# A change to a kernel

A Trainium2 kernel in raw Bass. Each change is traced through the code before it is run; then its result is given, and at the end why.

## The inputs

From the reference program:

~~~python
D_MODEL = 1024
BATCH = 1
SEQ = 512
DEPTH = 1
DEC_BATCH = 1
DEC_SEQ = 64
PAST_LEN = 256
CHUNK = 64
POOL_WIDTH = D_MODEL // 2
POOL_WINDOWS = (2, 4, 8, 16)
N_POOL_GROUPS = len(POOL_WINDOWS)
POOL_GROUP = POOL_WIDTH // N_POOL_GROUPS
POOL_HIST = max(POOL_WINDOWS) - 1
N_HEADS = 4
HEAD_DIM = D_MODEL // (4 * N_HEADS)
V_DIM = 2 * HEAD_DIM
QK_WIDTH = N_HEADS * 2 * HEAD_DIM
ATTN_WIDTH = N_HEADS * V_DIM
PROJ_WIDTH = POOL_WIDTH + 2 * QK_WIDTH + ATTN_WIDTH
MIX_WIDTH = POOL_WIDTH + ATTN_WIDTH
ATTN_SCALE = HEAD_DIM ** -0.5
Q_BLOCK = 128
NEG_INF = -1e30
N_GROUPS = 4
EXPERTS_PER_GROUP = 4
N_EXPERTS = N_GROUPS * EXPERTS_PER_GROUP
TOP_K = 2
D_EXPERT = 256
EPS = 1e-6
kernel_name = "hymba_pool_diffattn_hiermoe_stream_step"
_drawn_inputs = setup_inputs
def setup_inputs(seed: int = 0) -> dict:
    key = jax.random.key(seed)
    ks = jax.random.split(key, 24)
    f32 = jnp.float32
    nrm = lambda k, shape, s: jax.random.normal(k, shape, f32) * s
    return {
        "x_prompt": nrm(ks[0], (BATCH, SEQ, D_MODEL), 1.0),
        "x_sample": nrm(ks[1], (DEC_BATCH, DEC_SEQ, D_MODEL), 1.0),
        "cache_k": nrm(ks[2], (DEPTH, DEC_BATCH, PAST_LEN, N_HEADS, 2 * HEAD_DIM), 1.0),
        "cache_v": nrm(ks[3], (DEPTH, DEC_BATCH, PAST_LEN, N_HEADS, V_DIM), 1.0),
        "state_pool": nrm(ks[4], (DEPTH, DEC_BATCH, POOL_HIST, POOL_WIDTH), 1.0),
        "g_mix": 1.0 + nrm(ks[5], (DEPTH, D_MODEL), 0.05),
        "w_in": nrm(ks[6], (DEPTH, D_MODEL, PROJ_WIDTH), D_MODEL ** -0.5),
        "w_pool": nrm(ks[7], (DEPTH, N_POOL_GROUPS, POOL_GROUP, POOL_GROUP), POOL_GROUP ** -0.5),
        "pool_scale": 1.0 + nrm(ks[8], (DEPTH, POOL_WIDTH), 0.1),
        "lam_q1": nrm(ks[9], (DEPTH, HEAD_DIM), 0.1),
        "lam_k1": nrm(ks[10], (DEPTH, HEAD_DIM), 0.1),
        "lam_q2": nrm(ks[11], (DEPTH, HEAD_DIM), 0.1),
        "lam_k2": nrm(ks[12], (DEPTH, HEAD_DIM), 0.1),
        "g_subln": 1.0 + nrm(ks[13], (DEPTH, V_DIM), 0.05),
        "w_out": nrm(ks[14], (DEPTH, MIX_WIDTH, D_MODEL), MIX_WIDTH ** -0.5),
        "g_ffn": 1.0 + nrm(ks[15], (DEPTH, D_MODEL), 0.05),
        "w_group": nrm(ks[16], (DEPTH, D_MODEL, N_GROUPS), D_MODEL ** -0.5),
        "b_group": nrm(ks[17], (DEPTH, N_GROUPS), 0.01),
        "w_erouter": nrm(ks[18], (DEPTH, D_MODEL, N_EXPERTS), D_MODEL ** -0.5),
        "b_erouter": nrm(ks[19], (DEPTH, N_EXPERTS), 0.01),
        "w_gate": nrm(ks[20], (DEPTH, N_EXPERTS, D_MODEL, D_EXPERT), D_MODEL ** -0.5),
        "w_up": nrm(ks[21], (DEPTH, N_EXPERTS, D_MODEL, D_EXPERT), D_MODEL ** -0.5),
        "w_down": nrm(ks[22], (DEPTH, N_EXPERTS, D_EXPERT, D_MODEL), D_EXPERT ** -0.5),
        "g_final": 1.0 + nrm(ks[23], (D_MODEL,), 0.05),
    }
def setup_inputs(seed=0):
    import zlib
    import numpy as np
    out = dict(_drawn_inputs(seed))
    spreads = {}
    factors = {'lam_q1': 3.596,
     'lam_k1': 7.303,
     'b_group': 12.313,
     'b_erouter': 8.0,
     'lam_q2': 3.439,
     'lam_k2': 8.0}
    for name, (base, spread) in spreads.items():
        noise = np.random.default_rng([zlib.crc32(name.encode()), seed]).standard_normal(out[name].shape)
        drawn = base * np.exp(spread * noise) if base else spread * noise
        out[name] = __import__('jax').numpy.asarray(drawn.astype(out[name].dtype))
    for name, factor in factors.items():
        out[name] = (out[name] * factor).astype(out[name].dtype)
    return out
~~~

## The kernel

This version passes the check below. Parts that the changes do not touch are left out, as marked.

~~~python
import math
from contextlib import ExitStack
import numpy as np
import concourse.bass as bass
from concourse import mybir
F32 = mybir.dt.float32
F32R = mybir.dt.float32r
BF16 = mybir.dt.bfloat16
I32 = mybir.dt.int32
ALU = mybir.AluOpType
ACT = mybir.ActivationFunctionType
X = mybir.AxisListType.X
DS = bass.ds
P = 128
D = 1024
KC = D // P
N_PROMPT, N_SAMPLE = 512, 64
T = N_PROMPT + N_SAMPLE
NT = 5
PT = N_PROMPT // P
# ... lines 21 to 32 left out
G, EPG = 4, 4
E = G * EPG
FE = 256
FC = FE // P
NL = G + E
# ... lines 38 to 53 left out
def rows(t):
    return P if t < PT else N_SAMPLE
def build(nc, x_prompt, x_sample, cache_k, cache_v, state_pool, g_mix, w_in, w_pool, pool_scale,
# ... lines 57 to 60 left out
    with ctx:
# ... lines 62 to 78 left out
        vp_v = v_prompt.rearrange("a b (t p) h d -> (a b t) p (h d)", p=P)
        ks_v = k_sample.rearrange("a b s h d -> (a b s) (h d)")
        vs_v = v_sample.rearrange("a b s h d -> (a b s) (h d)")
        yp_v = y_prompt.rearrange("a (t p) d -> (a t) p d", p=P)
        ys_v = y_sample.rearrange("a s d -> (a s) d")
        wg_v = w_gate.rearrange("a e (p k) f -> (a e) p (k f)", k=KC)
        wu_v = w_up.rearrange("a e (p k) f -> (a e) p (k f)", k=KC)
        wd_v = w_down.rearrange("a e (c p) n -> (a e) p c n", p=P)
        h2_dram = nc.dram_tensor("h2_rows", (T, D), F32, kind="Internal").ap()
        y_dram = nc.dram_tensor("expert_rows", (NSLOT, D), F32, kind="Internal").ap()
        region_a, region_a_r = sb_both("region_a", [P, 12800])
        region_w, region_w_r = sb_both("region_w", [P, 8192])
        hT_hi, hT_lo = (region_a_r[:, b * 4608:(b + 1) * 4608].rearrange("p (k t) -> p k t", k=KC) for b in range(2))
        w_in_sb = [region_w[:, b * 4096:(b + 1) * 4096].rearrange("p (k n) -> p k n", k=KC) for b in range(2)]
        w_in_lo = [region_w_r[:, b * 4096:(b + 1) * 4096].rearrange("p (k n) -> p k n", k=KC) for b in range(2)]
        w_out_sb = region_w[:, :].rearrange("p (f n) -> p f n", f=KC)
        w_out_lo = region_w_r[:, :].rearrange("p (f n) -> p f n", f=KC)
        ring0, ring0_r = sb_both("ring0", [P, 6144])
        ring = [ring0[:, :], region_a[:, 0:6144], region_a[:, 6144:12288], region_w[:, 0:6144]]
        wg_sb = [r[:, 0:WB].rearrange("p (k f) -> p k f", k=KC) for r in ring]
        wu_sb = [r[:, WB:2 * WB].rearrange("p (k f) -> p k f", k=KC) for r in ring]
        wd_sb = [r[:, 2 * WB:3 * WB].rearrange("p (c n) -> p c n", c=FC) for r in ring]
        region_q = sb("region_q", [P, 5632])
        qT = region_q[:, 0:2304].rearrange("p (h t) -> p h t", h=H)
        kT = region_q[:, 2304:4608].rearrange("p (h t) -> p h t", h=H)
        kcT = region_q[:, 4608:5632].rearrange("p (h t) -> p h t", h=H)
        x2 = region_q[:, 0:NT * D].rearrange("p (t d) -> p t d", t=NT)
        mix, mix_r = sb_both("mix", [P, KC * T])
        mixT = mix[:, :].rearrange("p (k t) -> p k t", k=KC)
        mix_hi = mix_r[:, :].rearrange("p (k t) -> p k t", k=KC)
        w_in_hi = [a.rearrange("p (k n) -> p k n", k=KC) for a in (ring0_r[:, 0:4096], mix_r[:, 0:4096])]
        region_v = sb("region_v", [P, 3584])
        v_pr = region_v[:, 0:2048].rearrange("p (t n) -> p t n", t=PT)
# ... lines 112 to 118 stand in the diff
        k_st = region_a[:, 9216:9216 + NT * PW].rearrange("p (t n) -> p t n", t=NT)
        state_out = region_k[0:HIST, 0:1024].rearrange("p (b n) -> p b n", b=2)
        mix_lo = [region_a_r[:, 11520:11520 + T], region_a_r[:, 11520 + T:11520 + 2 * T], region_a_r[:, 8192:8192 + T],
                  region_k_r[:, 1024:1024 + T], *(region_a_r[:, 9216 + h * T:9216 + (h + 1) * T] for h in range(H))]
        mix_lo_heads = region_a_r[:, 9216:9216 + H * T].rearrange("p (h t) -> p h t", h=H)
        region_p, region_p_r = sb_both("region_p", [P, 2048])
        prob = region_p[:, :].rearrange("p (b c k) -> p b c k", b=2, c=2)
        xT = region_p[:, :].rearrange("p (b k s) -> p b k s", b=2, k=KC)
        region_t = sb("region_t", [P, 1536])
        aT = region_t[:, 0:1024].rearrange("p (b k) -> p b k", b=2)
        otok = region_t[:, 1024:1536]
        gact = region_t[:, 0:512].rearrange("p (b c s) -> p b c s", b=2, c=FC)
        heT = region_t[:, 512:1024].rearrange("p (b c s) -> p b c s", b=2, c=FC)
        region_x, region_x_r = sb_both("region_x", [P, 4096])
        xraw = region_x[:, 0:2048].rearrange("p (b d) -> p b d", b=2)
        xn = region_x[:, 2048:4096].rearrange("p (b d) -> p b d", b=2)
        EXT = HIST + N_PROMPT + HIST + N_SAMPLE
        S0 = 2 * HIST + N_PROMPT
        uext = region_x[:, 0:2 * EXT].rearrange("p (b t) -> p b t", b=2)
        usum = region_x[:, 2 * EXT:4 * EXT].rearrange("p (b t) -> p b t", b=2)
        w_pool_sb = region_x[:, 4 * EXT:4 * EXT + 512].rearrange("p (g e) -> p g e", g=H)
        xg = region_x[:, 0:2048].rearrange("p (b d) -> p b d", b=2)
        yst = region_x[:, 2048:4096].rearrange("p (b d) -> p b d", b=2)
        slot_to_token = region_x[:, D:D + NT * P].rearrange("p (t s) -> p t s", t=NT)
        w_hi_extra = sb("w_hi_extra", [P, D], F32R)
        w_out_hi = [region_p_r[:, 0:D], region_p_r[:, D:2 * D], region_x_r[:, 0:D], region_x_r[:, D:2 * D], ring0_r[:, 4096:5120], ring0_r[:, 5120:6144],
                    region_x_r[:, 3072:4096], w_hi_extra[:, :]]
        y1 = [mix[:, t * D:(t + 1) * D] for t in range(PT)] + [region_v[:, 2048:3072]]
        y2 = [region_w[:, 6144:7168], region_w[:, 7168:8192]] + [ring0[:, t * D:(t + 1) * D] for t in range(3)]
        gfin = region_k[:, 0:D]
        ident = sb("ident", [P, P])
        iota_row = sb("iota_row", [P, P])
        tri = sb("tri", [P, P], BF16)
# ... lines 152 to 156 left out
        wr = sb("wr", [P, KC, NL])
        bias = sb("bias", [P, NL])
# ... lines 159 to 167 left out
        rs = sb("rs", [P, 3, NT])
# ... lines 169 to 202 left out
        lg = rt(NT, NL)
# ... lines 204 to 221 left out
        ps = ctx.enter_context(nc.psum_tensor("ps", [P, 8, 512], F32))
# ... lines 223 to 294 left out
        x2_ready = sem("x2_ready")
        x2_squared = sem("x2_squared")
        h2n_ready = sem("h2n_ready")
        h2_stored = sems("h2_stored", 2)
        h2_transposed = sem("h2_transposed")
        h2T_dve = sem("h2T_dve")
        h2T_act = sem("h2T_act")
        router_done = sem("router_done")
# ... lines 303 to 365 left out
        def _(sp):
            def load_x(t):
                src = xp[t] if t < PT else xs
                sp.dma_start(xraw[0:rows(t), t % 2, :], src).then_inc(x_loaded[t % 2], 16)
            def load_w_in(j):
                b, buf = IN_ORDER[j], 1 - j % 2
                if j == 2:
                    for part, loaded in ((0, w_in_loaded[1]), (1, w_q_loaded)):
                        cols = slice(part * PW // 2, (part + 1) * PW // 2)
# ... lines 375 to 377 left out
                for k in range(0, KC, 2 if j == 0 else KC):
                    ks = slice(k, k + (2 if j == 0 else KC))
# ... lines 380 to 419 left out
            def load_w_out(half):
                f = slice(half * H, (half + 1) * H)
# ... lines 422 to 425 left out
            sp.dma_start(wr[:, :, 0:G], w_group.rearrange("a (p k) g -> (a p) k g", k=KC)).then_inc(consts_loaded, 16)
            sp.dma_start(wr[:, :, G:NL], w_erouter.rearrange("a (p k) g -> (a p) k g", k=KC)).then_inc(consts_loaded, 16)
            sp.dma_start(bias[:, 0:G], b_group.to_broadcast([P, G])).then_inc(consts_loaded, 16)
            sp.dma_start(bias[:, G:NL], b_erouter.to_broadcast([P, E])).then_inc(consts_loaded, 16)
# ... lines 430 to 435 left out
            for t in range(NT):
                src = xp[t] if t < PT else xs
                sp.dma_start(x2[0:rows(t), t, :], src).then_inc(xres_loaded[t], 16)
# ... lines 439 to 442 left out
            sp.wait_ge(h2_stored[0], 48)
            sp.wait_ge(h2_stored[1], 32)
# ... lines 445 to 450 left out
            sp.dma_start(gfin, g_final.rearrange("(a d) -> a d", a=1).to_broadcast([P, D])).then_inc(gfin_loaded, 16)
# ... lines 452 to 465 left out
            for i in range(E - RING, E - 1):
                store_rows(i, i % 2, slice(i * P, (i + 1) * P))
# ... lines 468 to 478 left out
            for t in range(NT):
# ... lines 480 to 483 left out
                sp.dma_start(yp_v[t] if t < PT else ys_v, y2[t][0:rows(t), :]).then_inc(out_stored, 16)
            sp.wait_ge(out_stored, 16 * NT)
        @block.gpsimd
        def _(pool):
            made = [0]
            def step(ins):
                made[0] += 1
                ins.then_inc(pool_step, 1)
                pool.wait_ge(pool_step, made[0])
# ... lines 493 to 519 left out
            for t in range(NT):
                pool.wait_ge(v_evac, t + 1)
                dst = vp_v[t] if t < PT else vs_v
                src = v_pr[:, t, :] if t < PT else v_sa[0:N_SAMPLE, 2, :]
                pool.dma_start(dst, src).then_inc(v_stored, 16)
            for t in range(NT):
                pool.wait_ge(ktok_evac, t + 1)
                pool.dma_start(kp_v[t] if t < PT else ks_v, k_st[0:rows(t), t, :]).then_inc(k_stored, 16)
            pool.wait_ge(lam_made, 1)
            pool.partition_broadcast(neglam[:, :], lam_t[0:1, 6:7]).then_inc(lam_spread, 1)
            for g in range(H):
# ... lines 531 to 534 left out
                src, shift = uext[:, g % 2, :], 1
                for lev in range(g + 1):
                    dst = usum[:, lev % 2, :]
                    lo = 2 * shift - 1
                    ins = pool.tensor_tensor(dst[:, lo:EXT], src[:, lo:EXT], src[:, lo - shift:EXT - shift], ALU.add)
                    step(ins)
                    src, shift = dst, 2 * shift
# ... lines 542 to 550 left out
            for t in range(NT):
                pool.wait_ge(h2n_ready, t + 1)
                pool.dma_start(h2_dram[t * P:t * P + rows(t), :], h2n[0:rows(t), t % 2, :]).then_inc(h2_stored[t % 2], 16)
# ... lines 554 to 556 left out
            pool.wait_ge(h2_stored[0], 48)
            pool.wait_ge(h2_stored[1], 32)
# ... lines 559 to 590 left out
            for j, t in enumerate(POOL_TILES):
                n = rows(t)
                pool.wait_ge(weighted, j + 1)
                step(pool.tensor_tensor(y1[t][0:n, :], y1[t][0:n, :], y2[t][0:n, :], ALU.add))
                pool.tensor_tensor(y1[t][0:n, :], y1[t][0:n, :], x2[0:n, t, :], ALU.add).then_inc(combined_by_pool, 1)
# ... lines 596 to 603 left out
        def _(pe):
            def transpose_x(t):
# ... lines 606 to 611 left out
                src = xn[0:n, t % 2, :].rearrange("p (q k) -> p k q", k=KC)
                for k in range(KC):
                    o = ps[:, 2 * (t % 2) + k // 4, (k % 4) * P:(k % 4) * P + n]
                    ins = pe.transpose(o, src[:, k, :], ident[0:n, 0:n])
# ... lines 616 to 633 left out
            def project_columns(bank, buf, k, c, half):
                t, c = slice(half * HALF, (half + 1) * HALF), slice(c * P, (c + 1) * P)
# ... lines 636 to 687 left out
            def scores(n):
# ... lines 689 to 692 left out
                for c in range(2):
                    r = slice(c * HD, (c + 1) * HD)
                    q = qT[r, h, t * P:t * P + rows(t)]
                    if t < PT:
                        ins = pe.matmul(ps[:, b + c, 0:(t + 1) * P], q, kT[r, h, 0:(t + 1) * P], start=True, stop=True)
                    else:
                        pe.matmul(ps[0:N_SAMPLE, b + c, 0:PAST], q, kcT[r, h, :], start=True, stop=True)
                        ins = pe.matmul(ps[0:N_SAMPLE, b + c, PAST:PAST + N_SAMPLE], q, kT[r, h, N_PROMPT:T],
                                        start=True, stop=True)
                ins.then_inc(scores_full, 1)
            def key_tiles(t):
                return [(k, P) for k in range(t + 1)] if t < PT else [(0, P), (1, P), (2, N_SAMPLE)]
# ... lines 705 to 714 left out
            def weighted_values(n):
# ... lines 716 to 723 left out
                for k, keys in tiles:
                    v = (v_pr if t < PT else v_sa)[0:keys, k, h * VD:(h + 1) * VD]
# ... lines 726 to 769 left out
            pe.wait_ge(aT_evac, UNITS)
            pe.wait_ge(w_pool_loaded, 32)
            for g in range(H):
                pe.wait_ge(diff_ready, g + 1)
                pe.matmul(ps[:, g, :], w_pool_sb[:, g, :], mixT[:, g, 0:N_PROMPT], start=True, stop=True).then_inc(pool_full, 1)
                ins = pe.matmul(ps[:, 4, g * N_SAMPLE:(g + 1) * N_SAMPLE], w_pool_sb[:, g, :],
                                mixT[:, g, N_PROMPT:T], start=True, stop=True)
            ins.then_inc(pool_full, 1)
            pe.wait_ge(u_evac_act, 2 * H)
            pe.wait_ge(oT_evac, NT - 1)
            for b in range(2):
                for g in range(H):
                    ins = pe.transpose(ps[0:HIST, 6 + b, g * P:(g + 1) * P], ustate[:, b, g, :], ident[:, :])
            ins.then_inc(state_full, 1)
            def project_out(t, half, features):
                n = rows(t)
                for f in features:
                    if t == 0 and half == 0:
                        pe.wait_ge(*((w_out_lo_by_pool, f - H + 1) if f >= H else (w_out_lo_ready, f + 1)))
                    if f == H and half == 0:
                        pe.wait_ge(oT_evac, t + 1)
                        if t >= 2:
                            pe.wait_ge(x2_ready, 2 * (t - 1))
                    if t == 0 and half == 0:
                        pe.wait_ge(pool_evac, 2 if f >= H else H)
                    if t == 1 and half == 0 and f == H:
                        pe.wait_ge(pool_evac, H)
                    if f < H and t == 0 and half == 0:
                        pe.wait_ge(pool_evac_sample, 1)
                    h = slice(half * 512, (half + 1) * 512)
                    ins = three_passes(ps[0:n, 2 * (t % 2) + half, :],
                                       mix_hi[:, f, t * P:t * P + n], mix_lo[f][:, t * P:t * P + n],
                                       w_out_hi[f][:, h], w_out_lo[:, f, h], f == H, f == H - 1)
                if features[-1] == H - 1:
# ... lines 804 to 816 stand in the diff
            def router_logits(t, chunks=range(KC)):
                pe.wait_ge(h2T_dve, t + 1)
                pe.wait_ge(h2T_act, t + 1)
                if t == 0:
                    pe.wait_ge(wr_scaled, 1)
# ... lines 822 to 828 stand in the diff
            heads, pools = range(H, 2 * H), range(H)
            for f in (heads, pools):
                for t in range(2):
                    project_out(t, 0, f)
                    project_out(t, 1, f)
                    if t == 1 and f is heads:
                        transpose_o(NT - 1)
            transpose_h2(0)
            for t in range(2, NT):
                project_out(t, 0, (*heads, *pools))
                router_logits(t - 2)
                project_out(t, 1, (*heads, *pools))
                transpose_h2(t - 1)
            router_logits(NT - 2, range(KC - 1))
            transpose_h2(NT - 1)
            router_logits(NT - 2, range(KC - 1, KC))
            router_logits(NT - 1)
            pe.wait_ge(mask_ready, 1)
            pe.matmul(ps[:, 5, 0:(NT + 1) * E], tri[:, :], msum_b.rearrange("p t e -> p (t e)"), start=True, stop=False)
            for t in range(NT):
                ins = pe.matmul(ps[:, 5, (t + 1) * E:(NT + 1) * E].rearrange("p (t e) -> p t e", e=E), ones[:, :],
                                msum_b[:, t, :].unsqueeze(1).to_broadcast([P, NT - t, E]), start=False, stop=(t == NT - 1))
            ins.then_inc(rank_full, 1)
            def slot_tokens(b, signal):
                for t in range(NT):
                    ins = pe.matmul(ps[:, 6 + b, 0:2], onehot_all[:, b, t, :], tokv[:, t, :], start=(t == 0), stop=(t == NT - 1))
                ins.then_inc(signal, 1)
            def transpose_rows(b, signal):
                src = xg[:, b, :].rearrange("p (q k) -> p k q", k=KC)
                for k in range(KC):
                    ins = pe.transpose(ps[:, k // 4, (k % 4) * P:(k % 4 + 1) * P], src[:, k, :], ident[:, :])
                ins.then_inc(signal, 1)
            def gate_up(slot, b, gate_signal, up_signal):
# ... lines 862 to 877 left out
            pe.wait_ge(x2_ready, NT)
# ... lines 879 to 909 left out
            with pe.If(n_ov > 0):
                with pe.Fori(0, MAXOV) as j:
                    with pe.If(j < n_ov):
                        pe.wait_ge(ov_onehot, j + 1)
                        for c in range(2):
                            for t in range(NT):
                                ins = pe.matmul(ps[:, 6, 0:2], onehot_all[:, c, t, :], tokv[:, t, :],
# ... lines 917 to 943 left out
        def _(act):
# ... lines 945 to 951 left out
            def row_root(t):
                n = rows(t)
                act.activation(rs[0:n, 0, t:t + 1], ss[0:n, t:t + 1], ACT.Sqrt, scale=1.0 / D,
                               bias=eps_col[0:n, 0:1]).then_inc(root_ready, 1)
# ... lines 956 to 958 left out
            def scale_x(t):
                n = rows(t)
                act.wait_ge(x_scale_ready, t + 1)
                act.activation(xn[0:n, t % 2, :], xraw[0:n, t % 2, :], ACT.Copy, scale=rs[0:n, 0, t:t + 1]).then_inc(xn_ready, 1)
# ... lines 963 to 970 left out
            def v_out(t):
                n = rows(t)
                act.wait_ge(v_full, t + 1)
                dst = v_pr[:, t, :] if t < PT else v_sa[0:N_SAMPLE, 2, :]
                act.copy(dst, ps[0:n, 4 + t % 2, :]).then_inc(v_evac, 1)
            def w_in_his(j, chunks=None):
                buf = 1 - j % 2
                for c in chunks or range(KC if j == 0 else H):
                    part = (slice(None), c, slice(None)) if j == 0 else (slice(None), slice(None), slice(c * P, (c + 1) * P))
# ... lines 980 to 1035 left out
            def exps(n):
                t, h = divmod(n, H)
                m, w = rows(t), (t + 1) * P if t < PT else PAST + N_SAMPLE
# ... lines 1039 to 1041 left out
                for c in range(2):
                    ins = act.activation(prob[0:m, n % 2, c, 0:w], ps[0:m, 2 * (n % 2) + c, 0:w], ACT.Exp,
                                         bias=negm[0:m, n % 2, c:c + 1], scale=-1.0,
                                         accum_out=psums[0:m, t, h, c:c + 1])
                ins.then_inc(exp_done, 1)
            def aT_out(n):
# ... lines 1048 to 1051 left out
                if t < PT:
                    w = (t + 1) * P
                    act.copy(aT[:, n % 2, 0:w], ps[:, 4, 0:w]).then_inc(aT_evac, 1)
                else:
                    two = lambda a: a.rearrange("p (k q) -> p k q", k=2)[:, :, 0:N_SAMPLE]
                    act.copy(two(aT[:, n % 2, 0:2 * P]), two(ps[:, 4, 0:2 * P]))
                    act.copy(aT[0:N_SAMPLE, n % 2, 2 * P:2 * P + N_SAMPLE],
                             ps[0:N_SAMPLE, 4, 2 * P:2 * P + N_SAMPLE]).then_inc(aT_evac, 1)
# ... lines 1060 to 1067 left out
                ins.then_inc(o_squared, 1)
            def u_out(blk):
                g, half = divmod(blk, 2)
                u = uext[:, g % 2, :]
                act.wait_ge(u_full, blk + 1)
                if half == 0:
                    if g >= 2:
                        act.wait_ge(u_summed, g - 1)
                        act.wait_ge(diff_ready, g - 1)
                    elif g == 0:
                        act.wait_ge(xn_ready, NT)
                    act.copy(u[:, HIST:HIST + T // 2], ps[:, 6, 0:T // 2]).then_inc(u_evac_act, 1)
                else:
                    n = N_PROMPT - T // 2
                    act.copy(u[:, HIST + T // 2:HIST + N_PROMPT], ps[:, 6, 0:n])
                    act.copy(u[:, S0:EXT], ps[:, 6, n:T // 2]).then_inc(u_evac_act, 1)
            exps(0)
            for n in range(UNITS):
                if n % 2 == 0 and 2 <= n <= 4 * H:
                    u_out(n // 2 - 1)
                if n + 1 < UNITS:
                    exps(n + 1)
                if n % H == 1 and n >= H:
                    o_squares(n // H - 1)
                aT_out(n)
                if 2 * H <= n < 4 * H and n % 2 == 0:
                    w_out_his((n - 2 * H) // 2)
            for c in range(H, 2 * H):
                w_out_his(c)
            for g in range(H):
                act.wait_ge(pool_full, g + 1)
                act.activation(mix_hi[:, g, 0:N_PROMPT], ps[:, g, :], ACT.Copy, scale=pscale[:, g:g + 1]).then_inc(pool_hi_ready, 1)
            o_squares(NT - 1)
# ... lines 1101 to 1107 stand in the diff
                    c = slice(half * 512, (half + 1) * 512)
                    act.activation(h2n[0:n, t % 2, c], x2[0:n, t, c], ACT.Square,
                                   accum_out=ss2[0:n, half, t:t + 1]).then_inc(x2_squared, 1)
            def h2T_evac(t):
                act.wait_ge(h2_transposed, t + 1)
                if t >= 1:
                    act.wait_ge(router_done, t)
                n = rows(t)
                act.copy(h2T[:, 4:KC, 0:n], ps[:, 5, :].rearrange("p (k t) -> p k t", k=4)[:, :, 0:n]).then_inc(h2T_act, 1)
            act.activation(warm[:, :], ones[:, 0:1], ACT.Sqrt)
            act.wait_ge(consts_loaded, 80)
            act.wait_ge(pv_done, UNITS)
            act.wait_ge(v_stored, 16 * NT)
            for t in range(NT):
                h2_square(t)
                if t == NT - 1:
                    h2T_evac(t - 1)
                act.wait_ge(x2_sum_ready, t + 1)
                row_root(t)
                if 1 <= t < NT - 1:
                    h2T_evac(t - 1)
            act.activation(warm[:, :], ones[:, 0:1], ACT.Exp)
            h2T_evac(NT - 1)
            act.wait_ge(gate_in, 1)
            act.activation(gex, gex, ACT.Exp).then_inc(gate_exp, 1)
            act.wait_ge(gate_in, 2)
            act.activation(rt1[:, 3, :], rt1[:, 3, :], ACT.Exp).then_inc(gate_exp, 1)
            act.activation(warm[:, :], gmix_sb[:, 0:1], ACT.Silu)
            def rows_out(b, k):
                return act.activation(xT[:, b, k, :], ps[:, 1, (k - 4) * P:(k - 3) * P], ACT.Copy, scale=gffn_sb[:, k:k + 1])
            act.wait_ge(h2T_dve, NT)
            act.sem_inc(y_evac_act, 1)
            act.wait_ge(xg_transposed, 1)
# ... lines 1141 to 1176 left out
            def square_acc(t):
                n = rows(t)
                act.wait_ge(acc_ready, t + 1)
                act.activation(x2[0:n, t, :], y1[t][0:n, :], ACT.Square, accum_out=ss[0:n, t:t + 1]).then_inc(acc_squared, 1)
            def root(tiles):
                c = slice(tiles[0], tiles[-1] + 1)
                act.wait_ge(acc_squared, tiles[-1] + 1)
                act.activation(rs[:, 0, c], ss[:, c], ACT.Sqrt, scale=1.0 / D, bias=eps_col[:, 0:1]).then_inc(root_ready, 1)
            def scale_out(t):
                n = rows(t)
                act.activation(y2[t][0:n, :], y2[t][0:n, :], ACT.Copy, scale=rs[0:n, 0, t:t + 1]).then_inc(out_by_act, 1)
# ... lines 1188 to 1203 left out
        def _(dve):
            steps = [0]
            def step(ins):
                steps[0] += 1
                ins.then_inc(dve_step, 1)
                dve.wait_ge(dve_step, steps[0])
            def wide(a, shape):
                return a.unsqueeze(len(a.shape)).to_broadcast(shape)
            def root_guess(y, m, tmp, half):
                dve.tensor_scalar(half, m, -0.5, None, ALU.mult)
                step(dve.tensor_scalar(tmp.bitcast(I32), m.bitcast(I32), 1, None, ALU.arith_shift_right))
                step(dve.tensor_scalar(y.bitcast(I32), tmp.bitcast(I32), -1.0, float(0x5F3759DF), ALU.mult, ALU.add))
            def root_step(y, tmp, half, signal=None):
# ... lines 1217 to 1221 left out
                last = dve.scalar_tensor_tensor(y, tmp, 1.5, y, ALU.add, ALU.mult)
# ... lines 1223 to 1229 left out
            def row_scale(t, roots, signal=None):
                n = rows(t)
                m, y, tmp, half = (rs[0:n, 1, t:t + 1], rs[0:n, 0, t:t + 1], rs[0:n, 2, t:t + 1], ovoff[0:n, t:t + 1])
                step(dve.tensor_scalar(m, ss[0:n, t:t + 1], 1.0 / D, EPS, ALU.mult, ALU.add))
                step(dve.tensor_scalar(half, m, -0.5, None, ALU.mult))
                dve.wait_ge(root_ready, roots)
                refine_root(y, tmp, half, signal)
                return y
            def hT_evac(t):
                n = rows(t)
                cols = slice(t * P, t * P + n)
# ... lines 1241 to 1249 left out
            def w_in_los(j, first, last):
                buf = 1 - j % 2
                for c in range(first, last):
                    part = (slice(None), c, slice(None)) if j == 0 else (slice(None), slice(None), slice(c * P, (c + 1) * P))
# ... lines 1254 to 1261 left out
            def x_scale(t):
                dve.wait_ge(x_squared, t + 1)
                row_scale(t, t + 1, x_scale_ready)
# ... lines 1265 to 1276 left out
            dve.tensor_reduce(lam_t[:, 0:2], lam_in[:, 0:2, :], X, ALU.add).then_inc(lam_dots, 1)
# ... lines 1278 to 1297 left out
            dve.tensor_scalar(lam_t[:, 6:7], lam_t[:, 4:5], -LAMBDA_INIT, None, ALU.add).then_inc(lam_made, 1)
# ... lines 1299 to 1301 left out
            def maxima(n):
                t, h = divmod(n, H)
                m, w, b = rows(t), (t + 1) * P if t < PT else PAST + N_SAMPLE, 2 * (n % 2)
                dve.wait_ge(scores_full, n + 1)
                if t < PT:
# ... lines 1307 to 1310 left out
            def differences(n):
                t, h = divmod(n, H)
                m, w = rows(t), (t + 1) * P if t < PT else PAST + N_SAMPLE
# ... lines 1314 to 1319 left out
                dve.scalar_tensor_tensor(prob[0:m, n % 2, 0, 0:w], prob[0:m, n % 2, 1, 0:w], coef[0:m, 1:2],
                                         prob[0:m, n % 2, 0, 0:w], ALU.mult, ALU.add).then_inc(a_ready, 1)
            def o_norm(t, part):
# ... lines 1323 to 1325 left out
                if part == 0:
# ... lines 1327 to 1330 left out
                    step(dve.tensor_scalar(q, q, 1.0 / VD, EPS, ALU.mult, ALU.add))
# ... lines 1332 to 1335 left out
                else:
                    root_step(fac, tmp, half)
                    step(dve.tensor_tensor(fac, fac, r0, ALU.mult))
                    dve.tensor_tensor(otok[0:m, :].rearrange("p (h v) -> p h v", h=H),
                                      ps[0:m, 5 + 2 * (t % 2), :].rearrange("p (h v) -> p h v", h=H),
                                      wide(fac, [m, H, VD]), ALU.mult).then_inc(o_ready, 1)
            def oT_out(t):
                m = rows(t)
                cols = slice(t * P, t * P + m)
# ... lines 1345 to 1375 left out
                    maxima(n + 1)
                if n >= 8 and n % H == 0:
                    oT_out(n // H - 2)
                if n % H == 2 and n < 4 * H:
                    u_history(n // H)
                differences(n)
                if n % H >= 1 and n >= H:
                    o_norm(n // H - 1, n % H - 1)
                if n % H == 0 and n >= 8:
                    window_diff((n - 8) // H)
            oT_out(NT - 2)
            window_diff(H - 1)
            for c in range(H, 2 * H):
                w_out_los(c)
            for g in range(H):
                dve.wait_ge(pool_hi_ready, g + 1)
                dve.scalar_tensor_tensor(mix_lo[g][:, 0:N_PROMPT], ps[:, g, :], pscale[:, g:g + 1], mix_hi[:, g, 0:N_PROMPT].bitcast(F32),
                                         ALU.mult, ALU.subtract).then_inc(pool_evac, 1)
            dve.wait_ge(pool_full, H + 1)
            step(dve.tensor_tensor(mix_hi[:, 0:H, N_PROMPT:T], ps[:, 4, 0:H * N_SAMPLE].rearrange("p (g t) -> p g t", g=H),
                                   wide(pscale[:, :], [P, H, N_SAMPLE]), ALU.mult))
            for g in range(H):
                ins = dve.scalar_tensor_tensor(mix_lo[g][:, N_PROMPT:T], ps[:, 4, g * N_SAMPLE:(g + 1) * N_SAMPLE],
                                               pscale[:, g:g + 1], mix_hi[:, g, N_PROMPT:T].bitcast(F32), ALU.mult, ALU.subtract)
            ins.then_inc(pool_evac_sample, 1)
            for part in range(3):
                o_norm(NT - 1, part)
            dve.wait_ge(state_full, 1)
            dve.tensor_copy(state_out[:, :, :], ps[0:HIST, 6:8, :]).then_inc(state_evac, 1)
            oT_out(NT - 1)
            def residual(t, half):
                n = rows(t)
                c = slice(half * 512, (half + 1) * 512)
# ... lines 1409 to 1421 stand in the diff
                if t >= 1:
                    dve.wait_ge(router_done, t)
                dve.tensor_copy(h2T[:, 0:4, 0:n], ps[:, 4, :].rearrange("p (k t) -> p k t", k=4)[:, :, 0:n]).then_inc(h2T_dve, 1)
            dve.wait_ge(consts_loaded, 80)
            dve.tensor_tensor(wr[:, :, :], wr[:, :, :], wide(gffn_sb[:, :], [P, KC, NL]), ALU.mult).then_inc(wr_scaled, 1)
            dve.wait_ge(state_stored, 32)
            step(dve.memset(lg[N_SAMPLE:P, NT - 1, :], 0.0))
            for t in range(NT):
                residual(t, 0)
# ... lines 1431 to 1445 stand in the diff
                yield lambda: dve.tensor_reduce(best, src, X, ALU.max)
                yield lambda: dve.tensor_tensor(mask, src, wide(best, shape), ALU.is_equal)
                yield lambda: dve.tensor_tensor(mask, mask, rev_b, ALU.mult)
                yield lambda: dve.tensor_reduce(scratch, mask, X, ALU.max)
                yield lambda: dve.tensor_tensor(out, mask, wide(scratch, shape), ALU.is_equal)
            dve.memset(msum_b[:, NT, :], 0.0)
            rev4 = rev[:, :].unsqueeze(1).to_broadcast(T4)
            rev16 = rev[:, :].unsqueeze(1).unsqueeze(1).to_broadcast(T44)
            of_group = list(first_max(gl, rt1[:, 0, :], rt4, rt1[:, 2, :], g1h, rev4, T4))
            first = list(first_max(el, grp[:, 0], rt16, grp[:, 2], top[:, 0], rev16, T44))
            second = list(first_max(rt16b, grp[:, 1], rt16, grp[:, 2], top[:, 1], rev16, T44))
            for a, b in zip(of_group, first):
                a()
                step(b())
            dve.tensor_tensor(gex, gl, wide(rt1[:, 0, :], T4), ALU.subtract).then_inc(gate_in, 1)
            step(dve.scalar_tensor_tensor(rt16b, top[:, 0], NEG, el, ALU.mult, ALU.add))
            for b in second:
                step(b())
            for c in range(2):
                out = m12[:, c].rearrange("p t (g j) -> p t g j", g=G)
                ins = dve.tensor_tensor(out, wide(g1h, T44), top[:, c], ALU.mult)
            step(ins)
# ... lines 1468 to 1473 stand in the diff
            dve.wait_ge(rank_full, 1)
            rank = ps[:, 5, 0:NT * E].rearrange("p (t e) -> p t e", t=NT)
            n_e = ps[:, 5, NT * E:(NT + 1) * E]
            step(dve.scalar_tensor_tensor(etmp, rank, 1.0, msum, ALU.add, ALU.mult))
            step(dve.tensor_scalar(rm[:, :, :], etmp, -1.0, None, ALU.add))
            iota_t = iota_row[:, :].unsqueeze(1).to_broadcast([P, NT, P])
            def expert_onehot(e, b):
                col = (rm[:, :, e:e + 1] if isinstance(e, int) else rm[:, :, DS(e, 1)]).rearrange("p t a -> p (t a)")
                return dve.tensor_tensor(onehot_all[:, b], iota_t, wide(col, [P, NT, P]), ALU.is_equal)
            def to_index(b):
                return dve.tensor_scalar(idx[:, b:b + 1], ps[:, 6 + b, 0:1], ps[:, 6 + b, 1:2],
                                         float(NOWHERE), ALU.add, ALU.add)
# ... lines 1486 to 1492 stand in the diff
                dve.wait_ge(idx_full, i + 1)
                to_index(i).then_inc(idx_ready, 1)
            expert_onehot(2, 0).then_inc(onehot_ready, 1)
            dve.wait_ge(gate_exp, 2)
            step(dve.tensor_reduce(rt1[:, 2, :], gex, X, ALU.add))
            step(dve.tensor_scalar(rt1[:, 1, :], rt1[:, 3, :], 1.0, None, ALU.add))
            step(dve.tensor_tensor(rt1[:, 1, :], rt1[:, 1, :], rt1[:, 2, :], ALU.mult))
            step(dve.reciprocal(wtok[:, 0, :], rt1[:, 1, :]))
            step(dve.tensor_tensor(wtok[:, 1, :], wtok[:, 0, :], rt1[:, 3, :], ALU.mult))
            step(dve.tensor_scalar(over, n_e, float(CAP), None, ALU.is_gt))
            for k in range(1, OVK):
                step(dve.scalar_tensor_tensor(over, n_e, float(CAP + k * P), over, ALU.is_gt, ALU.add))
            step(dve.tensor_copy(cum[:, 0, :], over))
            cur = 0
            for shift in (1, 2, 4, 8):
                step(dve.tensor_copy(cum[:, 1 - cur, 0:shift], cum[:, cur, 0:shift]))
                step(dve.tensor_tensor(cum[:, 1 - cur, shift:E], cum[:, cur, shift:E], cum[:, cur, 0:E - shift], ALU.add))
                cur = 1 - cur
            incl, start = cum[:, cur, :], cum[:, 1 - cur, :]
            step(dve.tensor_tensor(start, incl, over, ALU.subtract))
            step(dve.tensor_scalar(start, start, float(P), float(E * P - CAP), ALU.mult, ALU.add))
            step(dve.tensor_tensor(start, start, e128[:, :], ALU.subtract))
            dve.wait_ge(h2T_act, NT)
            dve.wait_ge(xg_transposed, 1)
            rows_out(0).then_inc(xT_dve, 1)
            step(dve.tensor_scalar(isov, rank, float(CAP), None, ALU.is_ge))
            over_e = lambda a: a.unsqueeze(1).to_broadcast([P, NT, E])
            step(dve.tensor_tensor(isov, isov, over_e(start), ALU.mult))
            step(dve.tensor_tensor(ylin, rank, isov, ALU.add))
            step(dve.tensor_tensor(ylin, ylin, over_e(e128[:, :]), ALU.add))
            for c in range(2):
                step(dve.tensor_tensor(etmp, m12[:, c], ylin, ALU.mult))
                step(dve.tensor_reduce(yslot_f[:, c, :], etmp, X, ALU.add))
# ... lines 1526 to 1530 left out
            dve.tensor_tensor(w_last[:, 0, :], w_last[:, 0, :], w_last[:, 1, :], ALU.add).then_inc(wslots_ready, 1)
            step(dve.tensor_tensor(jcmp, incl.unsqueeze(1).to_broadcast([P, MAXOV, E]), wide(jrow[:, :], [P, MAXOV, E]),
                                   ALU.is_le))
            step(dve.tensor_reduce(jsum, jcmp, X, ALU.add))
# ... lines 1535 to 1568 left out
            with dve.If(n_ov > 0):
                with dve.Fori(0, MAXOV) as j:
                    with dve.If(j < n_ov):
# ... lines 1572 to 1576 left out
                        for c in range(2):
                            ins = dve.tensor_tensor(onehot_all[:, c], iota_t, wide(ovoff[:, c * NT:(c + 1) * NT], [P, NT, P]),
# ... lines 1579 to 1586 left out
                        ov_do(dve.tensor_tensor(ovw[:, 0, :], ovw[:, 0, :], ovw[:, 1, :], ALU.add), 5)
                        ov_do(dve.tensor_scalar(slot_tok[:, :], ps[:, 6, 0:1], ps[:, 6, 1:2], float(NOWHERE), ALU.add, ALU.add), 6)
                        for t in range(NT):
                            ins = dve.tensor_scalar(slot_to_token[:, t, :], iota_row[:, :], float(t * P), slot_tok[:, 0:1],
                                                    ALU.add, ALU.is_equal)
                        ov_do(ins, OV_STEPS)
                        dve.wait_ge(ov_transposed, j + 1)
                        dve.tensor_tensor(xT[:, 0], ps[:, 0:2, :].rearrange("p b (k s) -> p (b k) s", k=4),
                                          wide(gffn_sb[:, :], [P, KC, P]), ALU.mult).then_inc(ov_xT_ready, 1)
# ... lines 1596 to 1600 left out
                        for t in range(NT):
                            n, b = rows(t), 4 - 2 * (t % 2)
                            dve.wait_ge(ov_combine_full, j * NT + (t + 1))
                            xt = x2[0:n, t, :].rearrange("p (b d) -> p b d", b=2)
                            dve.scalar_tensor_tensor(xt, ps[0:n, b:b + 2, :], ovw[0:n, 0, t:t + 1], xt,
                                                     ALU.mult, ALU.add).then_inc(ov_added, 1)
# ... lines 1607 to 1611 left out
            step(dve.tensor_scalar(slot_tok[:, :], ps[:, 7, 0:1], ps[:, 7, 1:2], float(NOWHERE), ALU.add, ALU.add))
            for t in range(NT):
                ins = dve.tensor_scalar(slot_to_token[:, t, :], iota_row[:, :], float(t * P), slot_tok[:, 0:1],
                                        ALU.add, ALU.is_equal)
            ins.then_inc(last_onehot, 1)
            def combine(t):
                n = rows(t)
                dve.wait_ge(y_gathered[t], 32)
                step(dve.scalar_tensor_tensor(y1[t][0:n, :], y1[t][0:n, :], wmain[0:n, 0, t:t + 1], x2[0:n, t, :],
                                              ALU.mult, ALU.add))
                step(dve.scalar_tensor_tensor(y1[t][0:n, :], y2[t][0:n, :], wmain[0:n, 1, t:t + 1], y1[t][0:n, :],
                                              ALU.mult, ALU.add))
            def add_last(t):
# ... lines 1625 to 1629 left out
                dve.scalar_tensor_tensor(acc, ps[0:n, b:b + 2, :], w_last[0:n, 0, t:t + 1], acc,
                                         ALU.mult, ALU.add).then_inc(acc_ready, 1)
            def finish(tiles, nth, others):
                c = slice(tiles[0], tiles[-1] + 1)
                m, y, tmp, half = rs[:, 1, c], rs[:, 0, c], rs[:, 2, c], ovoff[:, c]
                dve.wait_ge(acc_squared, tiles[-1] + 1)
                step(dve.tensor_scalar(m, ss[:, c], 1.0 / D, EPS, ALU.mult, ALU.add))
# ... lines 1637 to 1640 left out
                for t in tiles:
                    if t not in others:
                        n = rows(t)
                        dve.scalar_tensor_tensor(y2[t][0:n, :], y1[t][0:n, :], rs[0:n, 0, t:t + 1], gfin[0:n, :],
                                                 ALU.mult, ALU.mult).then_inc(out_by_dve, 1)
            dve.wait_ge(gfin_loaded, 16)
            step(dve.memset(ss[N_SAMPLE:P, NT - 1:NT], 1.0))
# ... lines 1648 to 1662 left out
_OUTS = [("y_prompt", (1, N_PROMPT, D)), ("y_sample", (1, N_SAMPLE, D)),
         ("k_prompt", (1, 1, N_PROMPT, H, 2 * HD)), ("v_prompt", (1, 1, N_PROMPT, H, VD)),
         ("pool_prompt", (1, 1, HIST, PW)),
         ("k_sample", (1, 1, N_SAMPLE, H, 2 * HD)), ("v_sample", (1, 1, N_SAMPLE, H, VD)),
# ... lines 1667 to 1682 left out
~~~

## The check

Each version is built for the chip and then run in the instruction-level simulator with its race detector on. The run must end, and the outputs must be finite and agree with the reference within bounds. A version can fail by a data race, a semaphore race, a deadlock, NaN or inf, wrong values, a read of memory that it has not written, or a refusal by the build. The simulator fills memory that was never written with NaN and refuses most reads of bytes that still belong to an earlier tile.

## Change 1, to the kernel above

~~~diff
--- before.py
+++ after.py
@@ -112,7 +112,7 @@
         v_sa = region_v[:, 2048:3584].rearrange("p (t n) -> p t n", t=3)
         h2n = region_v[:, 0:2048].rearrange("p (b d) -> p b d", b=2)
         h2T = region_v[:, 2048:3072].rearrange("p (k t) -> p k t", k=KC)
-        onehot_all = region_v[:, 0:640].bitcast(BF16).rearrange("p (b t s) -> p b t s", b=2, t=NT)
+        onehot_all = region_v[:, 1024:1664].bitcast(BF16).rearrange("p (b t s) -> p b t s", b=2, t=NT)
         region_k, region_k_r = sb_both("region_k", [P, 1792])
         hist_in = region_k[0:HIST, 1024:1024 + PW]
         kc_raw = region_k[:, 0:1024].rearrange("p (t n) -> p t n", t=2)
@@ -804,13 +804,13 @@
                     ins.then_inc(op_full, 1)
             def transpose_h2(t):
                 n = rows(t)
-                pe.wait_ge(h2n_ready, t + 1)
+                pe.wait_ge(x2_ready, 2 * t + 2)
                 if t == 0:
                     pe.wait_ge(oT_evac, NT)
                 if t >= 1:
                     pe.wait_ge(h2T_dve, t)
                     pe.wait_ge(h2T_act, t)
-                src = h2n[0:n, t % 2, :].rearrange("p (q k) -> p k q", k=KC)
+                src = x2[0:n, t, :].rearrange("p (q k) -> p k q", k=KC)
                 for k in range(KC):
                     ins = pe.transpose(ps[:, 4 + k // 4, (k % 4) * P:(k % 4) * P + n], src[:, k, :], ident[0:n, 0:n])
                 ins.then_inc(h2_transposed, 1)
@@ -822,7 +822,7 @@
                     pe.wait_ge(state_evac, 1)
                 n = rows(t)
                 for k in chunks:
-                    ins = pe.matmul(ps[0:n, 6, t * NL:(t + 1) * NL], h2T[:, k, 0:n], wr[:, k, :],
+                    ins = pe.matmul((ps[0:n, 6, t * NL:(t + 1) * NL] if t < PT else ps[0:n, 7, 0:NL]), h2T[:, k, 0:n], wr[:, k, :],
                                     start=(k == 0), stop=(k == KC - 1))
                 if chunks[-1] == KC - 1:
                     ins.then_inc(router_done, 1)
@@ -1101,7 +1101,6 @@
             def h2_square(t):
                 n = rows(t)
                 if t >= 2:
-                    act.wait_ge(h2_transposed, t - 1)
                     act.wait_ge(h2_stored[t % 2], 16 * (t // 2))
                 for half in range(2):
                     act.wait_ge(x2_ready, 2 * t + half + 1)
@@ -1409,13 +1408,19 @@
                 dve.wait_ge(op_full, 2 * t + half + 1)
                 dve.wait_ge(xres_loaded[t], 16)
                 dve.tensor_tensor(x2[0:n, t, c], ps[0:n, 2 * (t % 2) + half, :], x2[0:n, t, c], ALU.add).then_inc(x2_ready, 1)
-            def h2_norm(t):
+            def h2_sum(t):
                 n = rows(t)
                 dve.wait_ge(x2_squared, 2 * t + 2)
                 dve.tensor_tensor(ss[0:n, t:t + 1], ss2[0:n, 0, t:t + 1], ss2[0:n, 1, t:t + 1], ALU.add).then_inc(x2_sum_ready, 1)
                 dve.wait_ge(x2_sum_ready, t + 1)
-                y = row_scale(t, NT + t + 1)
-                dve.tensor_scalar(h2n[0:n, t % 2, :], x2[0:n, t, :], y, None, ALU.mult).then_inc(h2n_ready, 1)
+            def h2_rows(t):
+                n = rows(t)
+                dve.tensor_scalar(h2n[0:n, t % 2, :], x2[0:n, t, :], rs[0:n, 0, t:t + 1], None, ALU.mult).then_inc(h2n_ready, 1)
+            def logits(t):
+                n = rows(t)
+                dve.wait_ge(router_done, t + 1)
+                return dve.scalar_tensor_tensor(lg[0:n, t, :], ps[0:n, 7, 0:NL], rs[0:n, 0, t:t + 1],
+                                                bias[0:n, :], ALU.mult, ALU.add)
             def h2T_evac(t):
                 n = rows(t)
                 dve.wait_ge(h2_transposed, t + 1)
@@ -1431,15 +1436,19 @@
                 residual(t, 1)
                 if t >= 1:
                     h2T_evac(t - 1)
-                h2_norm(t)
+                h2_sum(t)
+                if t < NT - 1:
+                    row_scale(t, NT + t + 1)
+                    h2_rows(t)
             h2T_evac(NT - 1)
-            dve.wait_ge(router_done, NT)
+            row_scale(NT - 1, 2 * NT)
+            dve.wait_ge(router_done, NT - 1)
+            first_lg = lg[:, 0:PT, :]
+            step(dve.tensor_tensor(first_lg, ps[:, 6, 0:PT * NL].rearrange("p (t l) -> p t l", t=PT),
+                                   wide(rs[:, 0, 0:PT], [P, PT, NL]), ALU.mult))
+            dve.tensor_tensor(first_lg, first_lg, bias[:, :].unsqueeze(1).to_broadcast([P, PT, NL]), ALU.add)
+            step(logits(NT - 1))
             T4, T44 = [P, NT, G], [P, NT, G, EPG]
-            for t in (slice(0, PT), slice(PT, NT)):
-                n, m = (P, PT) if t.start == 0 else (N_SAMPLE, 1)
-                ins = dve.tensor_tensor(lg[0:n, t, :], ps[0:n, 6, t.start * NL:t.stop * NL].rearrange("p (t l) -> p t l", t=m),
-                                        bias[0:n, :].unsqueeze(1).to_broadcast([n, m, NL]), ALU.add)
-            step(ins)
             gl = lg[:, :, 0:G]
             el = lg[:, :, G:NL].rearrange("p t (g j) -> p t g j", g=G)
             def first_max(src, best, mask, scratch, out, rev_b, shape):
@@ -1468,6 +1477,7 @@
             step(dve.memset(m12[N_SAMPLE:P, :, NT - 1, :], 0.0))
             step(dve.tensor_tensor(msum, m12[:, 0], m12[:, 1], ALU.add))
             dve.tensor_copy(msum_b[:, 0:NT, :], msum).then_inc(mask_ready, 1)
+            h2_rows(NT - 1)
             step(dve.tensor_tensor(rt4, grp[:, 1], grp[:, 0], ALU.subtract))
             step(dve.tensor_tensor(rt4, rt4, g1h, ALU.mult))
             dve.tensor_reduce(rt1[:, 3, :], rt4, X, ALU.add).then_inc(gate_in, 1)
@@ -1486,7 +1496,6 @@
             def rows_out(b):
                 return dve.tensor_tensor(xT[:, b, 0:4, :], ps[:, 0, :].rearrange("p (k s) -> p k s", k=4),
                                          wide(gffn_sb[:, 0:4], [P, 4, P]), ALU.mult)
-            dve.wait_ge(h2_stored[0], 48)
             dve.wait_ge(h2_stored[1], 32)
             for i in range(2):
                 expert_onehot(i, i).then_inc(onehot_ready, 1)
~~~

### Trace

1. Hunks in order.
   - `onehot_all` moves inside `region_v` from 0:640 to 1024:1664.
   - `transpose_h2` waits on `x2_ready` and reads `x2`, not `h2n`; banks 4 and 5 are unchanged.
   - The `router_logits` output for t=4 goes to bank 7, columns 0:NL; t<4 stay in bank 6.
   - `h2_square` loses its `h2_transposed` wait.
   - `h2_norm` splits into `h2_sum`, `row_scale` and `h2_rows`; `logits` is new.
   - The loop tail and the `lg` computation are rewritten to multiply by `rs`.
   - `h2_rows(NT - 1)` is issued after `mask_ready`.
   - The DVE wait `h2_stored[0], 48` before the onehots goes.

2. `onehot_all` bytes. `h2n` is `region_v[:, 0:2048]`, so buffer 0 is 0:1024 (t=0,2,4) and buffer 1 is 1024:2048 (t=1,3). The new view holds 2·5·128 bf16 = 640 fp32 words, 1024:1664, all inside buffer 1 and below `h2T` at 2048. `y1[4]` is also at 2048. The last tiles in buffer 1 are t=1 and t=3, whose stores bring `h2_stored[1]` to 32. `dve.wait_ge(h2_stored[1], 32)` remains before `expert_onehot(0, 0)`. ACT's squares into buffer 1 precede DVE's own `x2_squared` wait. The removed wait guarded 0:640, which the onehots no longer touch. Some declarations (lines 169 to 202) are left out; no printed one lies over 1024:1664 at that time.

3. Does anything else rest on the removed `h2_stored[0], 48`? The readers of `h2_dram` are DMAs, and both SP and Pool keep `wait_ge(h2_stored[0], 48)` and `wait_ge(h2_stored[1], 32)`. `rows_out` on DVE writes `xT` in `region_p`. Nothing printed on DVE then rewrites `region_v` 0:1024.

4. PE reading `x2`. `residual(t, half)` increments `x2_ready` once per half, so 2t+2 means both halves of tile t: 2 for t=0, 6 for t=2, 10 for t=4. DVE is the only incrementer, in order. The operand is `x2[0:n, t, :]` with n=64 at t=4, and only those rows are written. ACT reads `x2` concurrently, which is harmless. Later writers of `x2` (`square_acc`, the overflow adds) come after routing, which needs `router_done`, and that follows the transposes on PE. Both the old and new sources are F32 with D columns, so the `(q k)` rearrangement is the same.

5. Does dropping the `h2_transposed` wait on ACT leave `h2n` unprotected? Its readers are now only Pool's stores. For t=2, ACT waits `h2_stored[0]` ≥ 16; t=3, `h2_stored[1]` ≥ 16; t=4, `h2_stored[0]` ≥ 32. PE no longer reads `h2n`. DVE's `h2_rows(t)` follows `wait_ge(x2_squared, 2 * t + 2)`, so it inherits the store wait through ACT. For t=4 that is `x2_squared` ≥ 10, after `h2_stored[0]` ≥ 32; the late `h2_rows(4)` is still behind it.

6. Loop t=0: residuals bring `x2_ready` to 2; ACT squares, `x2_squared` 2; `h2_sum` gives `x2_sum_ready` 1; `row_root(0)` brings `root_ready` to NT+1=6; `row_scale(0, 6)`; `h2_rows(0)` gives `h2n_ready` 1. Is `rs` finished before `h2_rows` reads it as a scalar? The Trainium skill on VectorE says an unguarded same-engine statistic used as scalar is read stale. The end of `refine_root` is left out, but the old `h2_norm` used the same `y` directly after the same signal-less call, with the same kind of scalar read, so the unchanged helper must wait there. The reads in `first_lg` and `logits` come later still.

7. Loop t=2: ACT waits `h2_stored[0]` 16, which needs `h2n_ready` 1, already given. DVE `h2T_evac(1)` waits `h2_transposed` 2 and `router_done` 1. PE at t=2 runs `router_logits(0)`, then `transpose_h2(1)` on `x2_ready` 4 and `h2T_dve`/`h2T_act` 1. All were issued earlier on their engines.

8. Loop t=4: DVE issues both residuals, `h2T_evac(3)` (`router_done` 3, from `router_logits(2)` in PE's t=4 trip) and `h2_sum(4)`. ACT does `h2_square(4)`, `h2T_evac(3)`, then `row_root(4)`. PE does `router_logits(3)` for 7 chunks, `transpose_h2(4)` on `x2_ready` 10 and evacuations 4, the last chunk (`router_done` 4), then waits for evacuations 5. DVE's `h2T_evac(4)` waits transposed 5 and `router_done` 4, both reachable. `row_scale(4, 10)` waits `root_ready` 10 = 2·NT, the value the old call had. No cycle forms.

9. Is the late `h2_rows(4)` a circular wait? Pool's tile 4 store and SP's `h2_stored[0]` 48 now come after `mask_ready`. DVE from the loop to `h2_rows(4)` waits only for PE (`router_done`), ACT (`root_ready`) and its own steps; the `state_stored` wait precedes the loop. Neither PE's router part nor ACT's tail waits for an expert load. The store is delayed, not blocked. The instruction waits for nothing itself, and its neighbour `rt4` touches other bytes.

10. PSUM. DVE reads bank 6 after `router_done` ≥ 4 while PE may be doing `router_logits(4)`. The PSUM page says a TensorE write against an engine access on one bank × quadrant raises a collision; here the write is in bank 7, so the pair is on different banks. Prior bank 7 use: tile 3's values and the state transposes; PE's `state_evac` wait at t=0 follows DVE's reads of both. For ACT's `o_squares(3)` read of bank 7, the state transposes had already overwritten it, under unchanged ordering. DVE reads bank 7 after `router_done` 5. The next printed writer, `slot_tokens` with b=1, is after routing. In bank 6 the tiles use disjoint columns; tile 3's split group has only transposes to banks 4 and 5 between, so no `start` clears its bits. In bank 7 the group starts with k=0 over 64 partitions, and exactly 64 are read.

11. Operands of the new instructions. `first_lg` is [P,4,20]; one PSUM input of 80 columns, and `wide(rs[:, 0, 0:PT], ...)` unsqueezes [P,4] to [P,4,1]. Tiles 0 to 3 fill all 128 rows of `rs`. `logits` has one PSUM tensor, an SBUF [64,1] scalar and bias [64,20]. All SBUF inputs start at partition 0. The first `first_lg` operation is stepped before the bias add reads it. The bias add itself carries no increment, but the stepped `logits` follows it on the same engine. The VectorE page says one intervening DVE operation removes the stale read, and the wait on `logits` lies between too.

12. Values. `wr` is scaled by `g_ffn`; Σ(x2·rs)·wr equals rs·Σ(x2·wr) since `rs` is per row. Bias is added after scaling. Rows 64:128 of `lg` at t=4 keep the stepped `memset` of 0; `logits` writes only 0:64. Only fp32 rounding differs. A flipped expert choice would need a near tie in a routing gap, which is unlikely.

13. Later reuse: `rs[:, 0, 4]` is read by `h2_rows(4)` before any final-norm write, which sits behind `acc_ready`. `h2_rows(4)` writes 64 rows of 0:1024, and the DMA stores `0:rows(4)`, matching.

14. No fault was met. The riskiest access is the onehot view lying over `h2n` buffer 1 while tile 4 is still live in buffer 0; `dve.wait_ge(h2_stored[1], 32)` closes it. Next is the bank 6 read beside the tile 4 matmul, closed by the move to bank 7. The version is forecast to pass, the remaining doubt being left-out aliases of `region_v` and near-tied routing.

Verdict before the run: it passes the check (chance of passing: 90 in 100).

### Result

The version passed the check. It also gave the right result on a Trainium2 chip.

## Why change 1 passed

A near version failed with a data race:

~~~text
PsumBankConflict: PSUM bank conflict (core 0): DVE READ(ps) and the earlier PE WRITE(ps) both use PSUM bank 6, partitions 0-31, and nothing orders them: the earlier instruction is PE instruction #1150 and engine DVE is only synchronized with PE instructions through #1124.
Prior Instruction I-1942 :  PE Matmult out=[dt.float32@ps_set+3092:[[4096, 128], [1, 20]]] in=[dt.float32@wr_set+20:[[160, 128], [1, 20]], dt.float32@region_v_set+2176:[[3584, 128], [1, 128]]] start_tensor_calc=False stop_tensor_calc=False tile_size=(128, 128) tile_position=(0, 0) 
[cut]
~~~

From that version to this one:

~~~diff
--- before.py
+++ after.py
@@ -823,5 +823,5 @@
                 n = rows(t)
                 for k in chunks:
-                    ins = pe.matmul(ps[0:n, 6, t * NL:(t + 1) * NL], h2T[:, k, 0:n], wr[:, k, :],
+                    ins = pe.matmul((ps[0:n, 6, t * NL:(t + 1) * NL] if t < PT else ps[0:n, 7, 0:NL]), h2T[:, k, 0:n], wr[:, k, :],
                                     start=(k == 0), stop=(k == KC - 1))
                 if chunks[-1] == KC - 1:
@@ -1420,5 +1420,5 @@
                 n = rows(t)
                 dve.wait_ge(router_done, t + 1)
-                return dve.scalar_tensor_tensor(lg[0:n, t, :], ps[0:n, 6, t * NL:(t + 1) * NL], rs[0:n, 0, t:t + 1],
+                return dve.scalar_tensor_tensor(lg[0:n, t, :], ps[0:n, 7, 0:NL], rs[0:n, 0, t:t + 1],
                                                 bias[0:n, :], ALU.mult, ALU.add)
             def h2T_evac(t):
@@ -1441,10 +1441,11 @@
                     row_scale(t, NT + t + 1)
                     h2_rows(t)
-                    if t >= 2:
-                        logits(t - 2)
             h2T_evac(NT - 1)
             row_scale(NT - 1, 2 * NT)
-            logits(NT - 3)
-            logits(NT - 2)
+            dve.wait_ge(router_done, NT - 1)
+            first_lg = lg[:, 0:PT, :]
+            step(dve.tensor_tensor(first_lg, ps[:, 6, 0:PT * NL].rearrange("p (t l) -> p t l", t=PT),
+                                   wide(rs[:, 0, 0:PT], [P, PT, NL]), ALU.mult))
+            dve.tensor_tensor(first_lg, first_lg, bias[:, :].unsqueeze(1).to_broadcast([P, PT, NL]), ALU.add)
             step(logits(NT - 1))
             T4, T44 = [P, NT, G], [P, NT, G, EPG]
~~~

The tightest place is PSUM bank 6, which PE fills with router logits tile by tile while DVE must read them. `dve.wait_ge(router_done, NT - 1)` lets the `first_lg` read start once tiles 0 to 3 are complete. The tile 4 matmuls, which may still be running, go to `ps[0:n, 7, 0:NL]`. DVE reads bank 7 only after `logits(NT - 1)` has waited for `router_done` 5.

The near version ran `logits(t - 2)` inside the loop and kept all tiles in bank 6. The message names a PE write to bank 6 at `ps_set+3092`. As 3092 = 6·512 + 20, the columns are tile 1's; `wr_set+20` and `region_v_set+2176` (2048 + 128) give k=1. The DVE read is likely `logits(0)`, issued in the t=2 trip. It waits for `router_done` 1, which says nothing about tile 1. PE's `router_logits(1)` waits for `h2T_dve` 2, which `h2T_evac(1)` gives before `logits(0)` is issued, so neither orders the other.

The rule comes from the message and the PSUM skill page: accesses by two engines to one bank and quadrant need an order, even when their columns are disjoint. Batching the read after tile 3 removes the in-loop conflicts. Moving tile 4 to bank 7 removes the one at the tail.

The trace in hindsight. Step 10 decided it: it paired the bank 6 read after `router_done` 4 with `router_logits(4)` and closed the pair by bank 7. Step 14 ranked that second, behind the `onehot_all` alias; the near run shows the bank to be a real hazard.

Step 9 is false in "waits only for PE (`router_done`)": after the loop, `h2T_evac(NT - 1)` also waits for `h2_transposed` 5. That too comes from PE, so the conclusion holds.

Step 6 rested on the left-out end of `refine_root`, step 2 on unseen declarations, and step 12 on a guess about near ties. The pass shows no race there and outputs within bounds on the inputs checked; the chip run also gave the right result.

To carry over. When a PSUM read is moved earlier, between an engine's successive matmul groups, check that every matmul into that bank and quadrant that could still run is either covered by the awaited count or itself waits for the read, not just the group whose columns are read.
